# A change to a kernel

A Trainium2 kernel in raw Bass. Each change is traced through the code before it is run; then its result is given, and at the end why.

## The inputs

From the reference program:

~~~python
D_MODEL = 2048
BATCH = 1
SEQ = 256
DEPTH = 1
SSM_WIDTH = D_MODEL // 2
SSM_GROUP = 16
SSM_GROUPS = SSM_WIDTH // SSM_GROUP
SSM_STATE = 64
ATTN_WIDTH = D_MODEL // 2
ATTN_HEADS = 8
ATTN_HEAD_DIM = ATTN_WIDTH // ATTN_HEADS // 2
ROPE_THETA = 10000.0
Q_BLOCK = 128
IN_WIDTH = SSM_WIDTH + 3 * ATTN_WIDTH + 2 * D_MODEL
N_GROUPS = 4
EXPERTS_PER_GROUP = 8
N_EXPERTS = N_GROUPS * EXPERTS_PER_GROUP
TOP_K = 2
D_FF_EXPERT = D_MODEL // 4
MOE_BLOCK = 128
NORM_EPS = 1e-6
SUBLN_EPS = 1e-5
kernel_name = "hybrid_s5_diffattn_hmoe_block"
~~~

The reference program's inputs, by name, type and shape:

~~~text
x: float32 [1, 256, 2048]
positions: int32 [1, 256]
norm1_w: float32 [1, 2048]
w_in: float32 [1, 2048, 8192]
ssm_lambda_re: float32 [1, 64, 64]
ssm_lambda_im: float32 [1, 64, 64]
ssm_log_dt: float32 [1, 64]
ssm_b_re: float32 [1, 64, 64, 16]
ssm_b_im: float32 [1, 64, 64, 16]
ssm_c_re: float32 [1, 64, 16, 64]
ssm_c_im: float32 [1, 64, 16, 64]
ssm_d: float32 [1, 1024]
ssm_glu_w: float32 [1, 1024, 1024]
ssm_glu_b: float32 [1, 1024]
attn_lambda_q1: float32 [1, 64]
attn_lambda_k1: float32 [1, 64]
attn_lambda_q2: float32 [1, 64]
attn_lambda_k2: float32 [1, 64]
attn_subln_w: float32 [1, 128]
w_proj_ssm: float32 [1, 1024, 2048]
w_proj_attn: float32 [1, 1024, 2048]
w_out: float32 [1, 2048, 2048]
norm2_w: float32 [1, 2048]
router_group_w: float32 [1, 2048, 4]
router_expert_w: float32 [1, 2048, 32]
expert_w_gate: float32 [1, 32, 2048, 512]
expert_w_up: float32 [1, 32, 2048, 512]
expert_w_down: float32 [1, 32, 512, 2048]
final_norm_w: float32 [2048]
~~~

## The kernel

This version passes the check below. Parts that the changes do not touch are left out, as marked.

~~~python
from contextlib import ExitStack
import concourse.bass as bass
from concourse import mybir
F32 = mybir.dt.float32
F32R = mybir.dt.float32r
I32 = mybir.dt.int32
U32 = mybir.dt.uint32
ALU = mybir.AluOpType
ACT = mybir.ActivationFunctionType
AX = mybir.AxisListType
P = 128
D = 2048
T = 256
TT = T // P
KT = D // P
W = 1024
WK = W // P
BLK = 512
CH = 8
CHF = CH * BLK
HK = CH // 2
# ... lines 22 to 27 stand in the diff
NJ = T // L
NQ = 4
QP = PR // NQ
H, HD = 8, 64
NG, EPG, NE = 4, 8, 32
# ... lines 33 to 48 left out
def bc(ap, axis, n):
    a = ap.unsqueeze(axis)
    s = list(a.shape)
    s[axis] = n
    return a.to_broadcast(s)
class Steps:
    def __init__(self, eng, sem):
        self.eng, self.sem, self.n = eng, sem, 0
    def __call__(self, ins):
        ins.then_inc(self.sem, 1)
        self.n += 1
        self.eng.wait_ge(self.sem, self.n)
def hybrid_block(nc, a, out, upto=99, dbg=None):
    ctx = ExitStack()
    with ctx:
# ... lines 64 to 68 left out
        def short(name, size):
            return nc.alloc_sbuf_tensor_at(name + "_r", [P, size], F32R, offset=place[name])
        def sem(name):
            return ctx.enter_context(nc.semaphore(name))
        ring = sb("ring", [P, DENSE_SLOTS * CHF])
        s3 = sb("s3", [P, CHF])
        r45 = sb("r45", [P, 2 * CHF])
        xa = sb("xa", [P, TT * D])
        ht = sb("ht", [P, KT * T])
# ... lines 78 to 80 left out
        sml = sb("sml", [P, 2048])
        par = sb("par", [P, 1056])
        bcw = sb("bcw", [P, 2048])
        rw = sb("rw", [P, KT * (NG + NE)])
        wp = sb("wp", [P, G * SM])
        ident = sb("ident", [P, P])
        mask = sb("mask", [P, 2 * P])
        ang = sb("ang", [P, 4 * 96])
# ... lines 89 to 94 stand in the diff
            t, c = (ring, c) if c < DENSE_SLOTS else (s3, 0) if c == 3 else (r45, c - 4)
            return t[:, c * CHF:(c + 1) * CHF]
        x_t = xa[:].rearrange("p (t d) -> p t d", t=TT)
        h_t = z[:, 0:TT * D].rearrange("p (t d) -> p t d", t=TT)
        hT = ht[:].rearrange("p (k t) -> p k t", k=KT)
        z_t = z[:].rearrange("p (t c) -> p t c", t=TT)
        bp = xa[:, 0:2048].rearrange("p (c q i m) -> p c q i m", c=2, q=QP, i=L)
        tq = xa[:, 2048:4096].rearrange("p (i x) -> p i x", i=L)
        up = xa[:, 2048:4096].rearrange("p (g i m) -> p g i m", g=16, i=L)
# ... lines 104 to 111 left out
        yp = ypk[:].rearrange("p (i x) -> p i x", i=L)
        st_j = st[:].rearrange("p (j c q) -> p j c q", c=2, q=PR)
        yg = st[:, 0:2048].rearrange("p (t c) -> p t c", t=TT)
# ... lines 115 to 136 left out
        qk = z_t[:, :, W:3 * W]
# ... lines 138 to 141 left out
        am = r45[:, 6144:6656]
        aT = r45[:, 6656:7168]
        sc8 = r45[:, 7168:7232]
        oa = xa[:, 0:2048].rearrange("p (t c) -> p t c", t=TT)
# ... lines 146 to 151 stand in the diff
        def pieces(base, rows):
            v = [z_r[:, 4096 * i + base:4096 * i + base + rows * T].rearrange("p (k t) -> p k t", k=rows) for i in range(2)]
            return [v[k // rows][:, k % rows] for k in range(2 * rows)], [v[n // (rows // 2)][:, 2 * (n % (rows // 2)):2 * (n % (rows // 2)) + 2]
                                                                         for n in range(rows)]
        yT_lo, yT_lo2 = pieces(0, 4)
        oT_lo, oT_lo2 = pieces(3 * W, 4)
        mT_lo, mT_lo2 = pieces(W, 8)
        def hi_slot(hc):
# ... lines 160 to 166 stand in the diff
        gu = z[:, 4096:5120].rearrange("p (c f) -> p c f", c=2)
        ys = z[:, 5120:7168].rearrange("p (n d) -> p n d", n=4)
        xg = z[:, 7168:7680]
        aTe = z[:, 7680:7808].rearrange("p (k s) -> p k s", k=FK)
# ... lines 171 to 178 left out
        cmp48 = bcw[0:1, 0:MAXI * NE].rearrange("p (i e) -> p i e", i=MAXI)
# ... lines 180 to 185 left out
        sela = ht[:, 1344:1408].rearrange("p (t s) -> p t s", t=TT)
        rem = ang[:, 0:4].rearrange("p (t k) -> p t k", t=TT)
        gw = ang[:, 4:8].rearrange("p (t k) -> p t k", t=TT)
        tabf = ang[0:1, 96:96 + 1 + MAXI]
# ... lines 190 to 206 stand in the diff
        PE_QK = 21
        PE_ROUND = 22
        LO_A0 = 2 + 4 + 4 * NQ + NQ + 8 + 2 * 6
        def blocks_of(wap, kt_total):
            return wap.rearrange("(p k) n -> p k n", k=kt_total)
        win = blocks_of(a["w_in"][0], KT)
# ... lines 213 to 215 left out
        wout = blocks_of(a["w_out"][0], KT)
        x_d = a["x"][0].rearrange("(t p) d -> p t d", p=P)
        out_d = out[0].rearrange("(t p) d -> p t d", p=P)
        def chunk3(c):
            return slot(c).rearrange("p (k n) -> p k n", k=CH)
        dense = []
        for n in range(2):
            dense.append(glu[:, :, n * BLK:(n + 1) * BLK])
        for n in range(4):
            dense.append(wps[:, :, n * BLK:(n + 1) * BLK])
            dense.append(wpa[:, :, n * BLK:(n + 1) * BLK])
        for n in range(4):
# ... lines 228 to 251 stand in the diff
            def expert_chunks(e):
                for name in ("expert_w_gate", "expert_w_up"):
                    w = a[name][0, e].rearrange("e (p k) n -> p (e k) n", k=KT)
                    for c in range(2):
                        yield w[:, c * CH:(c + 1) * CH, :], "k"
# ... lines 257 to 259 left out
            def fill(c, src, kind):
                s_ = EXP_SLOT[c]
                dst = chunk3(s_) if kind == "k" else slot(s_).rearrange("p (k n) -> p k n", k=2)
                sp.dma_start(dst, src).then_inc(full[s_], 16)
            for c, (src, kind) in enumerate(expert_chunks(bass.ds(0, 1))):
                if c == 0:
                    sp.wait_ge(S["mT_ps"], 1)
                elif c == 3:
                    sp.wait_ge(S["half_used"], N_HALF - 2)
                elif c == 4:
                    sp.wait_ge(S["half_used"], N_HALF)
                else:
                    sp.wait_ge(S["chunk_used"], N_DENSE - (3 - c if c < 3 else 0))
                fill(c, src, kind)
            sp.wait_ge(S["tab_ok"], 1)
            n_items = sp.value_load(tab[:, 0:1], min_val=1, max_val=MAXI)
            with sp.If(n_items > 1):
                with sp.Fori(1, n_items) as i:
                    e = sp.value_load(tab[:, bass.ds(i + 1, 1)], min_val=0, max_val=NE - 1)
                    for c, (src, kind) in enumerate(expert_chunks(bass.ds(e, 1))):
                        sp.wait_ge(S["item_chunk"], i * 6 + c - 5)
                        fill(c, src, kind)
            for t in range(TT):
                sp.wait_ge(S["out_ok"], t + 1)
                sp.dma_start(out_d[:, t, :], x_t[:, t, :]).then_inc(S["out_in"], 16)
            sp.wait_ge(S["out_in"], 16 * TT)
        @block.scalar
        def _(act):
            steps = Steps(act, S["act"])
            act.dma_start(w1c, a["norm1_w"][0].rearrange("(p k) -> p k", k=KT)).then_inc(S["norms_in"], 16)
            act.dma_start(w2c, a["norm2_w"][0].rearrange("(p k) -> p k", k=KT)).then_inc(S["norms_in"], 16)
            for n, name in enumerate(("ssm_lambda_re", "ssm_lambda_im")):
                src = a[name][0].rearrange("(g q r h) p -> q g r (h p)", g=4, q=NQ, h=2)
                for q in range(NQ):
                    act.dma_start(p32[q * 8:(q + 1) * 8, n * P:(n + 1) * P], src[q]).then_inc(S["lam_in"], 16)
            src = a["ssm_log_dt"][0].rearrange("(g q r h) -> q g r h", g=4, q=NQ, h=2)
            for q in range(NQ):
                act.dma_start(dt32[q * 8:(q + 1) * 8, :], src[q]).then_inc(S["dt_in"], 16)
            act.dma_start(invf[:], a["inv_freq"].partition_broadcast(P)).then_inc(S["consts_in"], 16)
            with nc.allow_non_contiguous_dma(reason="256 positions, one per partition"):
                act.dma_start(posi[:], a["positions"][0].rearrange("(t p) -> p t", p=P)).then_inc(S["consts_in"], 16)
            for n, name in enumerate(("q1", "k1", "q2", "k2")):
                act.dma_start(lamw[:, n * 64:(n + 1) * 64],
                              a[f"attn_lambda_{name}"][0].partition_broadcast(P)).then_inc(S["consts_in"], 16)
            act.dma_start(subw[:], a["attn_subln_w"][0].partition_broadcast(P)).then_inc(S["consts_in"], 16)
            act.wait_ge(S["x_in"], 32)
            for t in range(TT):
# ... lines 307 to 312 stand in the diff
            act.activation(mag, nr, ACT.Exp).then_inc(S["mag_done"], 1)
            act.wait_ge(S["lsum_ok"], 1)
            act.activation(lamv[:, 2:4], lamv[:, 0:2], ACT.Exp).then_inc(S["lexp_ok"], 1)
            act.wait_ge(S["arg_done"], 2)
# ... lines 317 to 319 left out
            def a_job(out_, cols, func=ACT.Copy):
                n = aj[0]
                aj[0] += 1
                act.wait_ge(S["a_ready"], n + 1)
                act.activation(out_, pb[6 + n % 2][:, 0:cols] if len(out_.shape) == 2 else out_x(out_, n, cols),
                               func).then_inc(S["a_free"], 1)
# ... lines 326 to 332 left out
            def block_out(b):
                for t in range(TT):
                    act.wait_ge(S["blk_ready"], 2 * b + t + 1)
# ... lines 336 to 341 left out
                    act.activation(dst, pb[2 * (b % 2) + t][:], ACT.Copy if b < 8 else ACT.Sigmoid).then_inc(S["blk_free"], 1)
# ... lines 343 to 350 left out
            def stage_c(q):
# ... lines 352 to 354 left out
                act.wait_ge(S["a_ready"], n + 1)
                aj[0] += 1
                act.activation(yp.rearrange("p i (g m) -> p g i m", g=16)[:, 4 * q:4 * q + 4],
                               pb[6 + n % 2][:].rearrange("p (g i m) -> p g i m", g=4, i=L),
                               ACT.Copy).then_inc(S["a_free"], 1)
            def exps(r):
# ... lines 361 to 363 left out
                    act.wait_ge(S["am_ok"], r)
                for c in range(2):
                    for h in range(nh):
                        act.activation(ex[:, c, h * K:(h + 1) * K], sm_[:, c, h * K:(h + 1) * K], ACT.Exp,
# ... lines 368 to 375 stand in the diff
                    act.wait_ge(S["y2_ok"], 1)
                elif hc >= 8:
                    act.wait_ge(S["half_used"], hc - 3)
                act.activation(r45_r[:, hi_slot(hc)], ring[:, raw_half(hc)], ACT.Copy).then_inc(S["hi_ok"], 1)
            def round_out(r):
                nh = 4 if r < 2 else 2
                a_job(aT, BLK)
                t = 0 if r < 2 else 1
                h0 = 4 * r if r < 2 else 2 * (r - 2)
# ... lines 385 to 392 stand in the diff
                    u_out()
                if c in PE_A:
                    stage_a(PE_A.index(c))
                if c in PE_C:
                    stage_c(PE_C.index(c))
                if c == PE_QK:
                    for n in range(8):
# ... lines 400 to 409 stand in the diff
                    act.wait_ge(S["gel_in"], 1)
                    act.activation(r45[:, 2048:4096], r45[:, 0:2048], ACT.Sigmoid, scale=GELU_S).then_inc(S["gel_sig"], 1)
            for n in range(4):
                a_job(oT_hi[:, 2 * n:2 * n + 2].rearrange("p k t -> p (k t)"), BLK)
            for n in range(4):
# ... lines 415 to 421 stand in the diff
            high(5)
            for n in range(4):
                a_job(yT_hi[:, 2 * n:2 * n + 2].rearrange("p k t -> p (k t)"), BLK)
            for hc in range(6, 24):
                high(hc)
            for n in range(8):
                a_job(mT_hi[:, 2 * n:2 * n + 2].rearrange("p k t -> p (k t)"), BLK)
            for hc in range(24, N_HALF):
                high(hc)
# ... lines 431 to 438 left out
            act.activation(xg, pb[0][:], ACT.Copy).then_inc(S["xg_sb"], 1)
# ... lines 440 to 442 left out
            with act.Fori(0, n_items) as i:
                act.wait_ge(S["gate_ps"], i + 1)
                act.activation(gu[:, 0], pb[2][:], ACT.Copy).then_inc(S["gate_sb"], 1)
                act.wait_ge(S["xt_ps"], i + 1)
                act.wait_ge(S["xg_ps"], i + 2)
                act.activation(xg, pb[0][:], ACT.Copy).then_inc(S["xg_sb"], 1)
                act.wait_ge(S["sum_ps"], i + 1)
                act.activation(sge, pb[4][:, 0:P], ACT.Sigmoid).then_inc(S["sig_ok"], 1)
                act.wait_ge(S["sc_ps"], i * 8 + 1)
                for n in range(4):
                    act.wait_ge(S["dn_ps"], i * 4 + n + 1)
                    act.activation(ys[:, n], pb[5 + n % 2][:], ACT.Copy).then_inc(S["dn_sb"], 1)
            act.wait_ge(S["moe_ok"], 1)
            for t in range(TT):
                act.activation(h2[:, t, :], x_t[:, t, :], ACT.Square, accum_out=ss[:, t:t + 1]).then_inc(S["fss_done"], 1)
            act.wait_ge(S["froot_done"], 1)
            act.activation(ss[:, 4:6], ss[:, 2:4], ACT.Sqrt).then_inc(S["fss_done"], 1)
        @block.gpsimd
        def _(pool):
            steps = Steps(pool, S["pool"])
            steps(pool.memset(ident[:], 0.0))
            pool.affine_select(out=ident[:], in_=ident[:], compare_op=ALU.not_equal, fill=1.0, base=0,
                               pattern=[[-1, P]], channel_multiplier=1).then_inc(S["ident_ok"], 1)
            for n, name in enumerate(("ssm_c_re", "ssm_c_im")):
                for g in range(4):
                    s_ = a[name][0, 16 * g:16 * g + 16].rearrange("(q h) m p -> h q m p", h=2)
                    for h in range(2):
                        pool.dma_start(cn[:, n, g, h * 64:(h + 1) * 64], s_[h]).then_inc(S["c_in"], 16)
# ... lines 471 to 478 stand in the diff
            pool.affine_select(out=mask[:, P:2 * P], in_=mask[:, P:2 * P], compare_op=ALU.is_ge, fill=NEG, base=0,
# ... lines 480 to 510 stand in the diff
                               pattern=[[1, P]], channel_multiplier=-1)
            pool.iota(iota, pattern=[[0, 4], [1, CAP]], base=0, channel_multiplier=0, allow_small_or_imprecise_dtypes=True)
            pool.iota(thr, pattern=[[CAP, 8]], base=0, channel_multiplier=0, allow_small_or_imprecise_dtypes=True)
            steps(pool.iota(i48, pattern=[[1, MAXI], [0, NE]], base=0, channel_multiplier=0, allow_small_or_imprecise_dtypes=True))
            pool.sem_inc(S["iota_ok"], 1)
            pool.wait_ge(S["tab_ok"], 1)
            pool.dma_start(bcw[:], a["final_norm_w"].partition_broadcast(P)).then_inc(S["fw_in"], 16)
            pool.wait_ge(S["fw_in"], 16)
        @block.vector
        def _(v):
            steps = Steps(v, S["dve"])
            vj = [0]
            def v_bank():
                n = vj[0]
                vj[0] += 1
                v.wait_ge(S["v_ready"], n + 1)
                return pb[4 + n % 2]
            v.wait_ge(S["dt_in"], 64)
            v.tensor_copy(p32[:, 2 * P:3 * P].rearrange("p (h s) -> p h s", h=2), bc(dt32, 2, 64)).then_inc(S["dt_spread"], 1)
# ... lines 530 to 533 left out
            for t in range(TT):
                ins = v.tensor_scalar(h_t[:, t, :], x_t[:, t, :], ss[:, 6 + t:7 + t], None, ALU.mult)
                ins.then_inc(S["h_done"], 1) if t == 0 else ins.then_inc(S["h_done"], 1)
            bank = v_bank()
            v.tensor_copy(lam3, bank[:, 0:96]).then_inc(S["v_free"], 1)
# ... lines 539 to 550 stand in the diff
            v.tensor_tensor(ang[:, 0:32], li, dt_, ALU.mult)
            v.wait_ge(S["consts_in"], 16 * 7)
            steps(v.tensor_copy(posf[:], posi[:]))
            for t in range(TT):
# ... lines 555 to 558 left out
            v.sem_inc(S["lsum_ok"], 1)
            kf, r_ = ang[:, 192:288], ang[:, 96:192]
            steps(v.tensor_scalar(kf, ang[:, 0:96], INV_2PI, ROUND, ALU.mult, ALU.add))
            steps(v.tensor_scalar(kf, kf, ROUND, None, ALU.subtract))
# ... lines 563 to 600 left out
            v.wait_ge(S["a_free"], 2)
# ... lines 602 to 645 left out
            for q in range(NQ):
# ... lines 647 to 652 left out
                v.sem_inc(S["bp_ok"], 1)
                bank = v_bank()
# ... lines 655 to 657 left out
                v.sem_inc(S["wp_ok"], 1)
                for c in range(2):
                    bank = v_bank()
                    src = bank[:].rearrange("p (q h j) -> p q h j", q=QP, h=2)
# ... lines 662 to 694 left out
            for part in range(2):
                v.wait_ge(S["blk_free"], 8 + 4 * part)
                for t in range(TT):
                    src = z_t[:, t, (part + 1) * W:(part + 2) * W].rearrange("p (h a d) -> p h a d", a=2, d=32)
# ... lines 699 to 707 left out
            v.wait_ge(S["bp_used"], NQ)
# ... lines 709 to 716 left out
            v.wait_ge(S["ca_used"], NQ)
            v.wait_ge(S["mask_ok"], 1)
            exps = [0, 8, 16, 20, 24, 28, 32]
            amw = [33 + 2 * r for r in range(7)]
            for r in range(6):
# ... lines 722 to 725 left out
                for c in range(2):
                    bank = v_bank()
                    v.tensor_tensor(sm_[:, c].rearrange("p (h k) -> p h k", h=nh),
                                    bank[:].rearrange("p (h k) -> p h k", h=nh), bc(mk, 1, nh), ALU.add).then_inc(S["v_free"], 1)
                v.wait_ge(S["v_free"], vj[0])
# ... lines 731 to 741 left out
                if r:
                    v.wait_ge(S["a_free"], amw[r])
# ... lines 744 to 747 left out
            v.wait_ge(S["a_free"], amw[6] + 1)
# ... lines 749 to 757 left out
            for t in range(TT):
                steps(v.tensor_tensor(oa4[:, t], oa4[:, t], bc(sc8[:, 40 + 8 * t:48 + 8 * t], 2, P), ALU.mult))
                steps(v.tensor_tensor(oa4[:, t], oa4[:, t], bc(subw[:], 1, H), ALU.mult))
            v.sem_inc(S["oa_ok"], 1)
# ... lines 762 to 769 stand in the diff
            steps(v.tensor_tensor(g0, g0, yg, ALU.mult))
            v.sem_inc(S["gel_in"], 1)
            v.wait_ge(S["gel_sig"], 1)
            steps(v.tensor_tensor(yg, yg, g1, ALU.mult))
            v.sem_inc(S["gelu_ok"], 1)
            lo = [0, 0]
            def low(n):
                for _ in range(n):
                    hc = lo[0]
                    lo[0] += 1
                    v.wait_ge(S["hi_ok"], hc + 1)
                    v.tensor_tensor(ring_r[:, raw_half(hc)], ring[:, raw_half(hc)], r45_r[:, hi_slot(hc)].bitcast(F32),
                                    ALU.subtract).then_inc(S["lo_ok"], 1)
            def low_x(hi, lo2, n_banks):
                for n in range(n_banks):
                    m = LO_A0 + lo[1]
                    lo[1] += 1
# ... lines 787 to 803 stand in the diff
            steps(v.tensor_tensor(yg, yg, g0, ALU.mult))
            v.sem_inc(S["y2_ok"], 1)
            low_x(yT_hi, yT_lo2, 4)
            low(1)
            for n in range(4):
                low(2)
                for t in range(TT):
                    gs = gs_t[:, t, n * BLK:(n + 1) * BLK]
                    v.wait_ge(S["blk_ready"], 37 + 4 * n + t)
                    steps(v.tensor_tensor(gs, gs, pb[t][:], ALU.mult))
                    v.sem_inc(S["out_free"], 1)
                low(2)
                for t in range(TT):
                    gs = gs_t[:, t, n * BLK:(n + 1) * BLK]
                    ga = ga_t[:, t, n * BLK:(n + 1) * BLK]
                    v.wait_ge(S["blk_ready"], 39 + 4 * n + t)
                    steps(v.tensor_tensor(ga, ga, pb[2 + t][:], ALU.mult))
                    v.sem_inc(S["out_free"], 1)
# ... lines 822 to 825 left out
            for n in range(4):
                low(4 if n < 3 else 2)
                for t in range(TT):
                    v.wait_ge(S["blk_ready"], 53 + 2 * n + t)
                    xs = x_t[:, t, n * BLK:(n + 1) * BLK]
                    steps(v.tensor_tensor(xs, xs, pb[2 * (n % 2) + t][:], ALU.add))
                    v.sem_inc(S["out_free"], 1)
# ... lines 833 to 841 left out
            for n in range(8):
                bank = v_bank()
                v.tensor_tensor(hT[:, 2 * n:2 * n + 2], bank[:].rearrange("p (k t) -> p k t", k=2),
                                bc(w2c[:, 2 * n:2 * n + 2], 2, T), ALU.mult).then_inc(S["v_free"], 1)
            v.wait_ge(S["v_free"], vj[0])
# ... lines 847 to 915 left out
            istep = S["istep"]
# ... lines 917 to 931 left out
            v.sem_inc(S["sc_free"], 1)
            with v.Fori(0, n_items) as i:
# ... lines 934 to 942 left out
                v.wait_ge(istep, i * 3 + 3)
                v.wait_ge(S["xg_ps"], i + 1)
                selection().then_inc(istep, 1)
                v.wait_ge(istep, i * 3 + 4)
# ... lines 947 to 950 left out
                v.tensor_copy(swt, pb[5][:, 0:T]).then_inc(S["swt_sb"], 1)
# ... lines 952 to 955 left out
                v.tensor_tensor(sge, sge, pb[4][:, 0:P], ALU.mult).then_inc(S["si_ok"], 1)
                v.wait_ge(S["si_ok"], i + 1)
                v.tensor_tensor(aTf, sge, pb[4][:, P:2 * P], ALU.mult).then_inc(S["at_ok"], 1)
                for n in range(4):
                    for t in range(TT):
                        m = 2 * n + t
                        v.wait_ge(S["sc_ps"], i * 8 + m + 2)
                        xs = x_t[:, t, n * BLK:(n + 1) * BLK]
                        v.tensor_tensor(xs, xs, pb[(7, 1)[m % 2]][:], ALU.add).then_inc(S["sc_free"], 1)
            v.wait_ge(S["sc_free"], n_items * 8 + 1)
            v.sem_inc(S["moe_ok"], 1)
            v.wait_ge(S["fss_done"], 2)
            steps(v.tensor_scalar(ss[:, 2:4], ss[:, 0:2], 1.0 / D, NORM_EPS, ALU.mult, ALU.add))
            v.sem_inc(S["froot_done"], 1)
            v.wait_ge(S["fss_done"], 3)
            steps(v.reciprocal(ss[:, 6:8], ss[:, 4:6]))
            v.wait_ge(S["fw_in"], 16)
            for t in range(TT):
                v.scalar_tensor_tensor(x_t[:, t, :], x_t[:, t, :], ss[:, 6 + t:7 + t], bcw[:],
                                       ALU.mult, ALU.mult).then_inc(S["out_ok"], 1)
        @block.tensor
        def _(pe):
            vj, aj = [0], [0]
            def v_bank():
                n = vj[0]
                vj[0] += 1
                if n >= 2:
                    pe.wait_ge(S["v_free"], n - 1)
                return pb[4 + n % 2]
            def a_bank():
                n = aj[0]
                aj[0] += 1
                if n >= 2:
                    pe.wait_ge(S["a_free"], n - 1)
                return pb[6 + n % 2]
            pe.wait_ge(S["ident_ok"], 1)
            pe.wait_ge(S["lam_in"], 16 * 8)
            pe.wait_ge(S["dt_spread"], 1)
            bank = v_bank()
            for n in range(3):
                ins = pe.transpose(bank[:, 32 * n:32 * n + 32], p32[:, n * P:(n + 1) * P], ident[0:32, 0:32])
            ins.then_inc(S["v_ready"], 1)
            pe.wait_ge(S["h_done"], 2)
            hs = h_t.rearrange("p t (d k) -> p t d k", k=KT)
            for n in range(8):
                bank = v_bank()
                for k in range(2):
                    for t in range(TT):
                        ins = pe.transpose(bank[:, (2 * k + t) * P:(2 * k + t + 1) * P], hs[:, t, :, 2 * n + k], ident[:])
                ins.then_inc(S["v_ready"], 1)
            pe.wait_ge(S["c_in"], 16 * 16)
            for c in range(2):
                bank = a_bank()
                for g in range(4):
# ... lines 1010 to 1032 stand in the diff
                    bank = a_bank()
                    for g in range(4):
                        ins = pe.transpose(bank[:, g * P:(g + 1) * P], up[:, 4 * n + g].rearrange("p i m -> p (i m)"), ident[:])
                    ins.then_inc(S["a_ready"], 1)
                pe.wait_ge(S["a_ready"], aj[0])
                pe.sem_inc(S["ut_ok"], 1)
                pe.wait_ge(S["cbd_ok"], 1)
            def stage_a(q):
                pe.wait_ge(S["bp_ok"], q + 1)
                for n in range(4):
                    bank = a_bank()
# ... lines 1044 to 1047 left out
                    ins.then_inc(S["a_ready"], 1)
                bank = v_bank()
# ... lines 1050 to 1054 left out
                ins.then_inc(S["v_ready"], 1)
                pe.wait_ge(S["v_ready"], vj[0])
                pe.sem_inc(S["bp_used"], 1)
                pe.wait_ge(S["a_free"], aj[0])
                for c in range(2):
                    bank = v_bank()
# ... lines 1061 to 1064 left out
                    ins.then_inc(S["v_ready"], 1)
                pe.wait_ge(S["v_ready"], vj[0])
                pe.sem_inc(S["s_used"], 1)
            def stage_c(q):
                pe.wait_ge(S["sbd_ok"], 1)
                pe.wait_ge(S["tq_in"], 16 * L * (q + 1))
                pe.wait_ge(S["ca_ok"], q + 1)
                bank = a_bank()
# ... lines 1073 to 1086 left out
                ins.then_inc(S["a_ready"], 1)
                pe.wait_ge(S["a_ready"], aj[0])
                pe.sem_inc(S["ca_used"], 1)
                pe.sem_inc(S["tq_used"], 1)
                if q == NQ - 1:
                    pe.wait_ge(S["a_free"], aj[0])
                    pe.sem_inc(S["yp_ok"], 1)
            def qk_turn():
                pe.wait_ge(S["qk_rot"], 1)
                for n in range(8):
                    bank = a_bank()
# ... lines 1098 to 1101 left out
                    ins.then_inc(S["a_ready"], 1)
                pe.wait_ge(S["a_free"], aj[0])
            def scores(r):
# ... lines 1105 to 1107 left out
                for c in range(2):
                    bank = v_bank()
# ... lines 1110 to 1113 left out
                    ins.then_inc(S["v_ready"], 1)
            def round_(r):
# ... lines 1116 to 1120 left out
                bank = a_bank()
                for n in range(4):
                    ins = pe.transpose(bank[:, n * P:(n + 1) * P], am[:, n * P:(n + 1) * P], ident[:])
                ins.then_inc(S["a_ready"], 1)
                pe.wait_ge(S["a_free"], aj[0])
                bank = a_bank()
# ... lines 1127 to 1132 left out
                ins.then_inc(S["a_ready"], 1)
            lo = [0]
            def turn(src, nk):
                sv = src.rearrange("p t (c k) -> p t c k", k=nk)
                for n in range(nk // 2):
                    bank = a_bank()
                    if lo[0] >= 2:
                        pe.wait_ge(S["alo_ok"], lo[0] - 1)
# ... lines 1141 to 1144 left out
                    ins.then_inc(S["a_ready"], 1)
            def half_product(hc, hi, low_, kt0, b0, first, last):
                pe.wait_ge(S["lo_ok"], hc + 1)
                w_hi = r45_r[:, hi_slot(hc)].rearrange("p (k n) -> p k n", k=HK)
                w_lo = ring_r[:, raw_half(hc)].rearrange("p (k n) -> p k n", k=HK)
                for kk in range(HK):
                    for t in range(TT):
                        x_hi = hi[:, kt0 + kk, t * P:(t + 1) * P]
                        x_lo = low_[kt0 + kk][:, t * P:(t + 1) * P]
                        for j, (x_, w_) in enumerate(((x_hi, w_hi), (x_hi, w_lo), (x_lo, w_hi))):
                            ins = pe.matmul(pb[b0 + t][:], x_, w_[:, kk, :], start=(first and kk == 0 and j == 0),
                                            stop=(last and kk == HK - 1 and j == 2))
                        if last and kk == HK - 1:
# ... lines 1158 to 1164 stand in the diff
                    u_turn()
                if c in PE_A:
                    stage_a(PE_A.index(c))
                if c in PE_C:
                    stage_c(PE_C.index(c))
# ... lines 1170 to 1172 left out
                if 0 <= c - PE_ROUND < 6:
                    round_(c - PE_ROUND)
            pe.wait_ge(S["oa_ok"], 1)
            turn(oa, WK)
            pe.wait_ge(S["a_ready"], aj[0])
# ... lines 1178 to 1181 left out
            pe.wait_ge(S["alo_ok"], lo[0])
            hc = 0
            for n in range(2):
                pe.wait_ge(S["blk_free"], 30 + 2 * n)
# ... lines 1186 to 1188 left out
                pe.wait_ge(S["blk_ready"], 32 + 2 * n + 2)
                pe.sem_inc(S["half_used"], 1)
                pe.sem_inc(S["chunk_used"], 1)
            pe.wait_ge(S["y2_ok"], 1)
            turn(yg, WK)
            pe.wait_ge(S["alo_ok"], lo[0])
            br = 36
            for n in range(4):
                for hi, low_, b0 in ((yT_hi, yT_lo, 0), (oT_hi, oT_lo, 2)):
                    pe.wait_ge(S["out_free"], 4 if n == 0 else 4 + 4 * (n - 1) + b0 + 2)
# ... lines 1199 to 1202 left out
                    pe.wait_ge(S["blk_ready"], br)
                    pe.sem_inc(S["half_used"], 1)
                    pe.sem_inc(S["chunk_used"], 1)
            pe.wait_ge(S["mrg_ok"], 1)
            turn(gs_t, KT)
            pe.wait_ge(S["a_ready"], aj[0])
            pe.sem_inc(S["mT_ps"], 1)
            pe.wait_ge(S["alo_ok"], lo[0])
            for n in range(4):
                b0 = 2 * (n % 2)
                pe.wait_ge(S["out_free"], 20 if n < 2 else 20 + 2 * (n - 1))
                for c in range(4):
                    half_product(hc, mT_hi, mT_lo, c * HK, b0, c == 0, c == 3)
                    hc += 1
                    if c == 1:
                        pe.wait_ge(S["half_used"], hc)
                        pe.sem_inc(S["chunk_used"], 1)
                pe.wait_ge(S["blk_ready"], 52 + 2 * n + 2)
                pe.sem_inc(S["half_used"], 1)
                pe.sem_inc(S["chunk_used"], 1)
            pe.wait_ge(S["h2_ok"], 1)
            for n in range(8):
                bank = v_bank()
# ... lines 1226 to 1228 left out
                ins.then_inc(S["v_ready"], 1)
            pe.wait_ge(S["h2T_ok"], 1)
            pe.wait_ge(S["rw_in"], 32)
# ... lines 1232 to 1260 left out
            pe.sem_inc(S["sc_ps"], 1)
            with pe.Fori(0, n_items) as i:
                pe.wait_ge(S["xt_sb"], i + 1)
                for part in range(2):
                    pe.wait_ge(S[("gate_sb", "up_sb")[part]], i + 1)
                    for c in range(2):
                        s_ = EXP_SLOT[2 * part + c]
                        pe.wait_ge(full[s_], i * 16 + 16 * (FILLS[s_] + 1))
                        wv = chunk3(s_)
                        for kk in range(CH):
                            kt = c * CH + kk
# ... lines 1272 to 1294 left out
                for c in (4, 5):
                    s_ = EXP_SLOT[c]
                    pe.wait_ge(full[s_], i * 16 + 16 * (FILLS[s_] + 1))
                pe.wait_ge(S["at_ok"], i + 1)
                for n in range(4):
                    if n >= 2:
                        pe.wait_ge(S["dn_sb"], i * 4 + n - 1)
                    for k in range(FK):
                        wv = slot(EXP_SLOT[4 + k // 2]).rearrange("p (k n) -> p k n", k=2)
# ... lines 1304 to 1307 left out
                pe.sem_inc(S["item_chunk"], 2)
# ... lines 1309 to 1332 left out
~~~

## The check

Each version is built for the chip and then run in the instruction-level simulator with its race detector on. The run must end, and the outputs must be finite and agree with the reference within bounds. A version can fail by a data race, a semaphore race, a deadlock, NaN or inf, wrong values, a read of memory that it has not written, or a refusal by the build. The simulator fills memory that was never written with NaN and refuses most reads of bytes that still belong to an earlier tile.

## Change 1, to the kernel above

~~~diff
--- before.py
+++ after.py
@@ -22,6 +22,9 @@
 HF = HK * BLK
 SLOTS = 6
 DENSE_SLOTS = 3
+PK = 2
+PF = PK * BLK
+RAW, HIS = 6, 4
 G, SP_, SM = 64, 64, 16
 PR = G // 2
 L = 8
@@ -89,6 +92,7 @@
         ring_r = short("ring", DENSE_SLOTS * CHF)
         r45_r = short("r45", 2 * CHF)
         ht_r, z_r = short("ht", KT * T), short("z", TT * 4096)
+        bcw_r = short("bcw", 2048)
         ypk_r, sml_r = short("ypk", 2048), short("sml", 2048)
         pb = [ctx.enter_context(nc.psum_tensor(f"pb{i}", [P, BLK], F32)) for i in range(8)]
         def slot(c):
@@ -146,6 +150,22 @@
         osq = xa[:, 2048:4096].rearrange("p (t c) -> p t c", t=TT)
         gs_t = s3[:].rearrange("p (t c) -> p t c", t=TT)
         ga_t = z_t[:, :, W:3 * W]
+        HTL = DENSE_SLOTS * CHF - 2048
+        def raw_piece(p):
+            r = p % RAW
+            o_ = (r if r < 4 else r + HIS) * PF
+            return slice(o_, o_ + PF)
+        def hi_piece(p):
+            o_ = (4 + p % HIS) * PF
+            return slice(o_, o_ + PF)
+        def low_h(n):
+            if n < 4:
+                return bcw_r[:, n * BLK:(n + 1) * BLK], bcw[:, n * BLK:(n + 1) * BLK]
+            o_ = HTL + (n - 4) * BLK
+            return ring_r[:, o_:o_ + BLK], ring[:, o_:o_ + BLK]
+        hT_lo = [low_h(kt // 2)[0][:, (kt % 2) * T:(kt % 2 + 1) * T] for kt in range(KT)]
+        d_b = sml[:, 0:W]
+        glu_bb = wp[:, 0:W]
         yT_hi = ypk_r[:].rearrange("p (k t) -> p k t", k=WK)
         oT_hi = sml_r[:].rearrange("p (k t) -> p k t", k=WK)
         mT_hi = ht_r[:].rearrange("p (k t) -> p k t", k=KT)
@@ -160,7 +180,7 @@
             i = 2 + hc % 2 if hc < 6 else (hc + 2) % 4
             return slice(i * HF, (i + 1) * HF)
         def raw_half(hc):
-            k = N_WIN + hc // 2
+            k = hc // 2
             o_ = (k % DENSE_SLOTS) * CHF + (hc % 2) * HF
             return slice(o_, o_ + HF)
         h2 = h_t
@@ -190,17 +210,19 @@
         tab = ang[0:1, 160:160 + 1 + MAXI].bitcast(I32)
         rwv = rw[:].rearrange("p (k e) -> p k e", k=KT)
         S = {n: sem(n) for n in (
-            "x_in norms_in lam_in dt_in b_in c_in consts_in bc_in rw_in ident_ok mask_ok st0_ok "
+            "x_in norms_in lam_in dt_in b_in c_in consts_in rw_in ident_ok mask_ok st0_ok "
             "ss_done root_done h_done dve act pool pe_params "
-            "v_ready v_free a_ready a_free hT_ok chunk_used blk_ready blk_free out_free dt_spread "
+            "v_ready v_free a_ready a_free chunk_used blk_ready blk_free out_free dt_spread "
             "dt_done mag_done arg_done sin_done lamx_in_done apow_done bp_ok bp_used bt_ok ct_ok cbd_ok "
             "uqkv_done up_ok uj_in ut_ok wp_ok s_used tq_zero tq_in tq_used ca_ok ca_used sbd_ok yp_ok yp_in "
             "gel_in gel_sig gelu_ok qk_rot qkT_ok nmx_ok ex_ok am_ok aT_ok aT_used o_ok osq_ok ort_ok oa_ok gates_ok "
             "glu_pre glu_sig y2_ok yT_ok oT_ok y2T_ok mrg_ok mT_ok x_again x2_ok scan cbd_zero sbd_zero "
             "lsum_ok lexp_ok mT_ps xfree ss2_done root2_done h2_ok h2T_ok lg_ps gex_in gex_ok pex_ok m_ok cnt_ps tab_ok iota_ok fw_in "
             "sel_ok xg_ps xg_sb xt_ps xt_sb gate_ps gate_sb up_ps up_sb sum_ps sig_ok swr_ok swt_ps swt_sb at_ok dn_ps dn_sb "
-            "hi_ok lo_ok half_used alo_ok si_ok istep sc_ps sc_free item_chunk moe_ok fss_done froot_done out_ok out_in").split()}
+            "piece_used whi_ok wlo_ok hx_ok hl_ok d_in gb_in hi_ok lo_ok half_used alo_ok si_ok istep sc_ps sc_free item_chunk moe_ok fss_done froot_done out_ok out_in").split()}
         full = [sem(f"slot{i}_full") for i in range(SLOTS)]
+        first_full = [sem(f"first_half{i}_full") for i in range(2)]
+        w_full = [sem(f"piece{i}_full") for i in range(RAW)]
         block = ctx.enter_context(nc.Block())
         PE_A = (5, 7, 9, 11)
         PE_C = (17, 18, 19, 20)
@@ -228,24 +250,60 @@
             for c in range(2):
                 dense.append(wout[:, c * CH:(c + 1) * CH, n * BLK:(n + 1) * BLK])
         N_WIN = 32
-        N_DENSE = N_WIN + len(dense)
+        N_PIECE = N_WIN * CH // PK
+        PPC = CH // PK
+        N_DENSE = len(dense)
         N_HALF = 2 * len(dense)
-        EXP_SLOT = (3, 2, 0, 5, 4, 1)
-        FILLS = [len(range(s, N_DENSE, DENSE_SLOTS)) for s in range(DENSE_SLOTS)] + [0, 0, 0]
+        EXP_SLOT = (3, 0, 1, 5, 4, 2)
+        FILLS = [len(range(s, N_DENSE, DENSE_SLOTS)) - (s == 0) for s in range(DENSE_SLOTS)] + [0, 0, 0]
         @block.sync
         def _(sp):
             for t in range(TT):
                 sp.dma_start(x_t[:, t, :], x_d[:, t, :]).then_inc(S["x_in"], 16)
+            for p in range(N_PIECE):
+                if p >= RAW:
+                    sp.wait_ge(S["piece_used"], p - RAW + 1)
+                b, c = p // (2 * PPC), p % (2 * PPC)
+                sp.dma_start(ring[:, raw_piece(p)].rearrange("p (k n) -> p k n", k=PK),
+                             win[:, c * PK:(c + 1) * PK, b * BLK:(b + 1) * BLK]).then_inc(w_full[p % RAW], 16)
+                if p == 4 * PPC + RAW + 1:
+                    sp.wait_ge(S["blk_free"], 4)
+                    sp.wait_ge(S["a_free"], 2)
+                    sp.wait_ge(S["lsum_ok"], 1)
+                    for f in range(4):
+                        for t in range(TT):
+                            sp.dma_start(yp[32 * f + 16 * t:32 * f + 16 * t + 16],
+                                         z_t[:, t, f * 256:(f + 1) * 256]).then_inc(S["uj_in"], 16)
+                for q in range(NQ):
+                    if p == ((PE_A[3] + 1) if q == 0 else (PE_C[q - 1] + 1)) * PPC + RAW:
+                        if q == 0:
+                            sp.wait_ge(S["tq_zero"], 1)
+                            sp.wait_ge(S["wp_ok"], NQ)
+                            sp.wait_ge(S["bp_ok"], NQ)
+                            sp.dma_start(d_b, a["ssm_d"][0].partition_broadcast(P)).then_inc(S["d_in"], 16)
+                        else:
+                            sp.wait_ge(S["tq_used"], q)
+                        for i in range(L):
+                            sp.dma_start(tq[0:SM * (i + 1), i, :],
+                                         wp[SM * (L - 1 - i):P, q * 256:(q + 1) * 256]).then_inc(S["tq_in"], 16)
+                if p == (PE_C[3] + 1) * PPC + RAW:
+                    sp.wait_ge(S["yp_ok"], 1)
+                    for f in range(4):
+                        for t in range(TT):
+                            sp.dma_start(yg[:, t, f * 256:(f + 1) * 256],
+                                         yp[32 * f + 16 * t:32 * f + 16 * t + 16]).then_inc(S["yp_in"], 16)
+                    sp.wait_ge(S["tq_in"], 16 * L * NQ)
+                    sp.dma_start(glu_bb, a["ssm_glu_b"][0].partition_broadcast(P)).then_inc(S["gb_in"], 16)
+            sp.wait_ge(S["piece_used"], N_PIECE)
             for k in range(N_DENSE):
                 if k >= DENSE_SLOTS:
                     sp.wait_ge(S["chunk_used"], k - DENSE_SLOTS + 1)
-                if k < N_WIN:
-                    b, c = k // 2, k % 2
-                    src = win[:, c * CH:(c + 1) * CH, b * BLK:(b + 1) * BLK]
+                if k == 0:
+                    for c in range(2):
+                        sp.dma_start(chunk3(0)[:, c * HK:(c + 1) * HK], dense[0][:, c * HK:(c + 1) * HK]).then_inc(first_full[c], 16)
                 else:
-                    src = dense[k - N_WIN]
-                sp.dma_start(chunk3(k % DENSE_SLOTS), src).then_inc(full[k % DENSE_SLOTS], 16)
-                if k == 42:
+                    sp.dma_start(chunk3(k % DENSE_SLOTS), dense[k]).then_inc(full[k % DENSE_SLOTS], 16)
+                if k == 10:
                     sp.wait_ge(S["xfree"], 1)
                     for t in range(TT):
                         sp.dma_start(x_t[:, t, :], x_d[:, t, :]).then_inc(S["x_again"], 16)
@@ -307,6 +365,18 @@
                 act.activation(h_t[:, t, :], x_t[:, t, :], ACT.Square, accum_out=ss[:, t:t + 1]).then_inc(S["ss_done"], 1)
             act.wait_ge(S["root_done"], 1)
             act.activation(ss[:, 4:6], ss[:, 2:4], ACT.Sqrt).then_inc(S["ss_done"], 1)
+            def high_w(p):
+                if p >= N_PIECE:
+                    return
+                act.wait_ge(w_full[p % RAW], 16 * (p // RAW + 1))
+                if p >= HIS:
+                    act.wait_ge(S["piece_used"], p - HIS + 1)
+                act.activation(ring_r[:, hi_piece(p)], ring[:, raw_piece(p)], ACT.Copy).then_inc(S["whi_ok"], 1)
+            for p in range(HIS):
+                high_w(p)
+            for n in range(8):
+                act.wait_ge(S["v_free"], n + 2)
+                act.activation(ht_r[:, n * BLK:(n + 1) * BLK], low_h(n)[1], ACT.Copy).then_inc(S["hx_ok"], 1)
             act.wait_ge(S["pe_params"], 1)
             act.activation(dt_, ldt, ACT.Exp).then_inc(S["dt_done"], 1)
             act.wait_ge(S["arg_done"], 1)
@@ -368,8 +438,11 @@
                                        bias=sc8[:, 8 + c * 4 + h:9 + c * 4 + h], scale=SCALE,
                                        accum_out=sc8[:, 16 + c * 4 + h:17 + c * 4 + h]).then_inc(S["ex_ok"], 1)
             def high(hc):
-                k = N_WIN + hc // 2
-                act.wait_ge(full[k % DENSE_SLOTS], 16 * (k // DENSE_SLOTS + 1))
+                k = hc // 2
+                if k == 0:
+                    act.wait_ge(first_full[hc], 16)
+                else:
+                    act.wait_ge(full[k % DENSE_SLOTS], 16 * (k // DENSE_SLOTS + (k % DENSE_SLOTS > 0)))
                 if 2 <= hc < 6:
                     act.wait_ge(S["half_used"], hc - 1)
                 elif 6 <= hc < 8:
@@ -385,8 +458,11 @@
                 a_job(oa[:, t, h0 * P:(h0 + nh) * P], nh * P)
             for c in range(N_WIN):
                 r = c - PE_ROUND
+                high_w(PPC * (c + 1))
                 if 0 <= r < 6:
                     exps(r)
+                for p in range(1, PPC):
+                    high_w(PPC * (c + 1) + p)
                 if c % 2:
                     block_out(c // 2)
                 if c == PE_A[0]:
@@ -400,10 +476,6 @@
                         a_job(qkT[:, 2 * n:2 * n + 2].rearrange("p h t -> p (h t)"), BLK)
                 if 0 <= r < 6:
                     round_out(r)
-                if c == PE_ROUND + 8:
-                    act.wait_ge(S["oa_ok"], 1)
-                    high(0)
-                    high(1)
                 if c == PE_ROUND + 6:
                     act.wait_ge(S["osq_ok"], 1)
                     act.activation(sc8[:, 40:56], sc8[:, 24:40], ACT.Sqrt).then_inc(S["ort_ok"], 1)
@@ -415,7 +487,7 @@
                 if n == 0:
                     act.wait_ge(S["yp_in"], 16 * 8)
                 a_job(yT_hi[:, 2 * n:2 * n + 2].rearrange("p k t -> p (k t)"), BLK)
-            for hc in (2, 3, 4):
+            for hc in range(5):
                 high(hc)
             act.wait_ge(S["glu_pre"], 1)
             act.activation(r45[:, 0:2048], r45[:, 0:2048], ACT.Sigmoid).then_inc(S["glu_sig"], 1)
@@ -471,8 +543,6 @@
             for n, name in enumerate(("ssm_b_re", "ssm_b_im")):
                 pool.dma_start(braw[:, n].rearrange("p g q m -> p (g q) m"),
                               a[name][0].rearrange("(q h) p m -> (h p) q m", h=2)).then_inc(S["b_in"], 16)
-            pool.dma_start(bcw[:, 0:W], a["ssm_d"][0].partition_broadcast(P)).then_inc(S["bc_in"], 16)
-            pool.dma_start(bcw[:, W:2 * W], a["ssm_glu_b"][0].partition_broadcast(P)).then_inc(S["bc_in"], 16)
             pool.dma_start(rwv[:, :, 0:NG], a["router_group_w"][0].rearrange("(p k) e -> p k e", k=KT)).then_inc(S["rw_in"], 16)
             pool.dma_start(rwv[:, :, NG:NG + NE], a["router_expert_w"][0].rearrange("(p k) e -> p k e", k=KT)).then_inc(S["rw_in"], 16)
             steps(pool.memset(mask[:], 0.0))
@@ -480,31 +550,19 @@
                                pattern=[[-1, P]], channel_multiplier=1).then_inc(S["mask_ok"], 1)
             pool.memset(r45[:, 2048:4096], 0.0).then_inc(S["cbd_zero"], 1)
             pool.memset(st_j[:, 0], 0.0).then_inc(S["st0_ok"], 1)
-            pool.wait_ge(S["blk_free"], 4)
-            pool.wait_ge(S["a_free"], 2)
-            pool.wait_ge(S["lsum_ok"], 1)
-            for f in range(4):
-                for t in range(TT):
-                    pool.dma_start(yp[32 * f + 16 * t:32 * f + 16 * t + 16],
-                                   z_t[:, t, f * 256:(f + 1) * 256]).then_inc(S["uj_in"], 16)
-            pool.wait_ge(S["uj_in"], 16 * 8)
-            pool.wait_ge(S["h_done"], 2)
-            pool.tensor_copy(up, yp.rearrange("p i (g m) -> p g i m", g=16)).then_inc(S["up_ok"], 1)
-            pool.wait_ge(S["ut_ok"], 1)
-            pool.memset(xa[:, 2048:4096], 0.0).then_inc(S["tq_zero"], 1)
-            pool.wait_ge(S["tq_zero"], 1)
-            pool.wait_ge(S["wp_ok"], NQ)
-            for q in range(NQ):
-                if q:
-                    pool.wait_ge(S["tq_used"], q)
-                for i in range(L):
-                    pool.dma_start(tq[0:SM * (i + 1), i, :],
-                                   wp[SM * (L - 1 - i):P, q * 256:(q + 1) * 256]).then_inc(S["tq_in"], 16)
-            pool.wait_ge(S["yp_ok"], 1)
-            for f in range(4):
-                for t in range(TT):
-                    pool.dma_start(yg[:, t, f * 256:(f + 1) * 256],
-                                   yp[32 * f + 16 * t:32 * f + 16 * t + 16]).then_inc(S["yp_in"], 16)
+            def low_w(p):
+                pool.wait_ge(S["whi_ok"], p + 1)
+                pool.tensor_tensor(ring_r[:, raw_piece(p)], ring[:, raw_piece(p)], ring_r[:, hi_piece(p)].bitcast(F32),
+                                   ALU.subtract).then_inc(S["wlo_ok"], 1)
+            for p in range(N_PIECE):
+                low_w(p)
+                if p == PPC * (PE_A[0] + 1) - 1:
+                    pool.wait_ge(S["uj_in"], 16 * 8)
+                    pool.wait_ge(S["h_done"], 2)
+                    pool.tensor_copy(up, yp.rearrange("p i (g m) -> p g i m", g=16)).then_inc(S["up_ok"], 1)
+                if p == PPC * (PE_A[0] + 2) - 1:
+                    pool.wait_ge(S["ut_ok"], 1)
+                    pool.memset(xa[:, 2048:4096], 0.0).then_inc(S["tq_zero"], 1)
             pool.wait_ge(S["x2_ok"], 1)
             steps(pool.memset(yT[:, 0], 1.0))
             pool.affine_select(out=lt, in_=lt, compare_op=ALU.is_gt, fill=0.0, base=0,
@@ -539,12 +597,17 @@
             v.wait_ge(S["v_free"], 1)
             v.sem_inc(S["pe_params"], 1)
             v.wait_ge(S["norms_in"], 32)
+            def low_hT(n):
+                lo_, f = low_h(n)
+                v.wait_ge(S["hx_ok"], n + 1)
+                v.tensor_tensor(lo_, f, ht_r[:, n * BLK:(n + 1) * BLK].bitcast(F32), ALU.subtract).then_inc(S["hl_ok"], 1)
             for n in range(8):
                 bank = v_bank()
-                v.tensor_tensor(hT[:, 2 * n:2 * n + 2], bank[:].rearrange("p (k t) -> p k t", k=2),
+                v.tensor_tensor(low_h(n)[1].rearrange("p (k t) -> p k t", k=2), bank[:].rearrange("p (k t) -> p k t", k=2),
                                 bc(w1c[:, 2 * n:2 * n + 2], 2, T), ALU.mult).then_inc(S["v_free"], 1)
-            v.wait_ge(S["v_free"], 9)
-            v.sem_inc(S["hT_ok"], 1)
+                if n:
+                    low_hT(n - 1)
+            low_hT(7)
             v.wait_ge(S["dt_done"], 1)
             steps(v.tensor_tensor(nr, lr, dt_, ALU.mult))
             v.sem_inc(S["arg_done"], 1)
@@ -762,8 +825,8 @@
             g0 = r45[:, 0:2048].rearrange("p (t c) -> p t c", t=TT)
             g1 = r45[:, 2048:4096].rearrange("p (t c) -> p t c", t=TT)
             v.wait_ge(S["yp_in"], 16 * 8)
-            v.wait_ge(S["bc_in"], 32)
-            steps(v.tensor_tensor(g0, z_t[:, :, 0:W], bc(bcw[:, 0:W], 1, TT), ALU.mult))
+            v.wait_ge(S["d_in"], 16)
+            steps(v.tensor_tensor(g0, z_t[:, :, 0:W], bc(d_b, 1, TT), ALU.mult))
             steps(v.tensor_tensor(yg, yg, g0, ALU.add))
             steps(v.tensor_tensor(g0, yg, yg, ALU.mult))
             steps(v.tensor_scalar(g0, g0, GELU_C, 1.0, ALU.mult, ALU.add))
@@ -787,17 +850,17 @@
                     v.wait_ge(S["a_free"], m + 1)
                     v.tensor_tensor(lo2[n], pb[6 + m % 2][:].rearrange("p (k t) -> p k t", k=2),
                                     hi[:, 2 * n:2 * n + 2].bitcast(F32), ALU.subtract).then_inc(S["alo_ok"], 1)
-            low(2)
             low_x(oT_hi, oT_lo2, 4)
             low_x(yT_hi, yT_lo2, 4)
-            low(2)
+            low(4)
+            v.wait_ge(S["gb_in"], 16)
             for n in range(2):
                 if n == 1:
                     low(1)
                 for t in range(TT):
                     v.wait_ge(S["blk_ready"], 33 + 2 * n + t)
                     v.tensor_tensor(g0[:, t, n * BLK:(n + 1) * BLK], pb[2 * n + t][:],
-                                    bcw[:, W + n * BLK:W + (n + 1) * BLK], ALU.add).then_inc(S["out_free"], 1)
+                                    glu_bb[:, n * BLK:(n + 1) * BLK], ALU.add).then_inc(S["out_free"], 1)
             v.wait_ge(S["out_free"], 4)
             v.sem_inc(S["glu_pre"], 1)
             v.wait_ge(S["glu_sig"], 1)
@@ -1010,23 +1073,29 @@
                     ins = pe.transpose(bank[:, g * P:(g + 1) * P], cn[:, c, g, :], ident[:])
                 ins.then_inc(S["a_ready"], 1)
             def w_in_chunk(k):
-                b, c, s_ = k // 2, k % 2, k % DENSE_SLOTS
+                b, c = k // 2, k % 2
                 b0 = 2 * (b % 2)
                 if c == 0 and b >= 2:
                     pe.wait_ge(S["blk_free"], 2 * (b - 1))
-                pe.wait_ge(full[s_], 16 * (k // DENSE_SLOTS + 1))
-                wv = chunk3(s_)
-                for kk in range(CH):
-                    for t in range(TT):
-                        ins = pe.matmul(pb[b0 + t][:], hT[:, c * CH + kk, t * P:(t + 1) * P], wv[:, kk, :],
-                                        start=(c == 0 and kk == 0), stop=(c == 1 and kk == CH - 1))
-                        if c == 1 and kk == CH - 1:
-                            ins.then_inc(S["blk_ready"], 1)
-                if c == 0:
-                    ins.then_inc(S["chunk_used"], 1)
-                else:
+                for p in range(PPC * k, PPC * (k + 1)):
+                    pe.wait_ge(S["wlo_ok"], p + 1)
+                    w_hi = ring_r[:, hi_piece(p)].rearrange("p (k n) -> p k n", k=PK)
+                    w_lo = ring_r[:, raw_piece(p)].rearrange("p (k n) -> p k n", k=PK)
+                    for kk in range(PK):
+                        kt = PK * (p % (2 * PPC)) + kk
+                        for t in range(TT):
+                            x_hi = ht_r[:, kt * T + t * P:kt * T + (t + 1) * P]
+                            x_lo = hT_lo[kt][:, t * P:(t + 1) * P]
+                            for j, (x_, w_) in enumerate(((x_hi, w_hi), (x_hi, w_lo), (x_lo, w_hi))):
+                                ins = pe.matmul(pb[b0 + t][:], x_, w_[:, kk, :], start=(kt == 0 and j == 0),
+                                                stop=(kt == KT - 1 and j == 2))
+                            if kt == KT - 1:
+                                ins.then_inc(S["blk_ready"], 1)
+                    if kt < KT - 1:
+                        ins.then_inc(S["piece_used"], 1)
+                if c == 1:
                     pe.wait_ge(S["blk_ready"], 2 * b + 2)
-                    pe.sem_inc(S["chunk_used"], 1)
+                    pe.sem_inc(S["piece_used"], 1)
             def u_turn():
                 pe.wait_ge(S["up_ok"], 1)
                 for n in range(4):
@@ -1158,7 +1227,7 @@
                             ins.then_inc(S["blk_ready"], 1)
                 if not last:
                     ins.then_inc(S["half_used"], 1)
-            pe.wait_ge(S["hT_ok"], 1)
+            pe.wait_ge(S["hl_ok"], 8)
             for c in range(N_WIN):
                 w_in_chunk(c)
                 if c == PE_A[0]:
~~~

### Trace

1. The diff, in order.
- Constants PK=2, PF=1024, RAW=6, HIS=4.
- View bcw_r over bcw.
- Views raw_piece, hi_piece, low_h and hT_lo over ring and bcw; d_b over sml[0:1024]; glu_bb over wp.
- raw_half drops the N_WIN offset.
- Semaphores bc_in and hT_ok go; piece_used, whi_ok, wlo_ok, hx_ok, hl_ok, d_in, gb_in, first_full[2] and w_full[6] come.
- N_DENSE, EXP_SLOT and FILLS change.
- SP loads 128 pieces and takes over the pool's uj, tq and yp DMAs plus the d and glu_b loads.
- ACT gains high_w and the ht_r copies; high(0) and high(1) move later.
- Pool gains low_w.
- DVE gains low_hT and changes its bias sources.
- PE does w_in as three F32R products.

2. Do the ring regions overlap? Ring is 3*4096 = 12288 floats. Raw slots 0..3 cover 0..4095. Hi slots 4..7 cover 4096..8191. Raw slots 4 and 5 use r+4 = 8 and 9, so 8192..10239. HTL = 10240, and four 512-wide pieces end at 12287. They are disjoint. low_h for n<4 fills bcw 0..2047 exactly. No tensor grows. The name `bcw_r` uses place["bcw"], and the sb("bcw") call comes earlier.

3. The x split. DVE writes low_h(n)[1] and brings v_free to n+2 (lam3 gave 1). ACT `wait_ge(S["v_free"], n + 2)`, then writes ht_r. DVE `wait_ge(S["hx_ok"], n + 1)` and subtracts in place. For n=0: v_free 2, hx_ok 1, hl_ok 1. For n=7: v_free 9, hx_ok 8, hl_ok 8. DVE reads its own earlier output only after a round trip through ACT, so the same-engine read hazard the Trainium skill describes on the VectorE page is covered by a semaphore. PE waits hl_ok 8. Could ACT be stuck earlier in high_w(0..3)? Those wait only for w_full 16 from unconditional loads. The old bcw[0:2048] DMAs from the pool are removed, so they cannot overwrite hT_lo. The fw_in DMA and cmp48 come after the routing.

4. Piece indexing. SP: p=0 is block 0, k 0..1; p=13 is block 1, c=5, k 10..11; p=127 is block 15, k 14..15. PE: chunk k covers pieces 4k..4k+3, kt = 2*(p%8)+kk, which agrees. start is at kt=0, j=0 per bank; stop is at kt=15, j=2. x_hi at kt*256+t*128 matches ACT's copy of (k t); hT_lo[kt] is half kt%2 of low_h(kt//2). Each bank keeps one accumulation group, so has_written is cleared once per group.

5. Are the piece_used counts right? Pieces with p%8<7 increment on their last matmul, 7 per block; the eighth comes after `wait_ge(S["blk_ready"], 2 * b + 2)` by sem_inc. That is 8 per block and 128 in all, in order, because matmuls complete in order. Piece 6 overwrites raw slot 0 after piece_used 1. Hi piece 4 overwrites hi slot 0 after piece_used 1. w_full[0] for piece 6 needs 32; its DMA is issued after PE used piece 0, hence after ACT passed 16, so no two DMAs in flight share a semaphore.

6. ACT/PE/pool cycle? ACT in iteration c handles pieces 4c+4..4c+7; the last needs piece_used 4c+4, which is chunk c finished. PE chunk c needs wlo_ok up to 4c+4, from pieces ACT handled in iteration c-1. The extra stages on PE follow chunk c, and ACT serves them after high_w. exps(r) sits after the first piece, needing only piece_used 4c+1, and PE's scores precede that chunk's completion or follow work ACT has already drained. At c=31 high_w returns. No cycle appears.

7. Pool waits. After low_w(23) it waits uj_in 128; SP issues these at p = 16+6+1 = 23, having piece_used 18 and waiting blk_free 4 (blocks 0 and 1, ACT iteration 3), a_free 2 and lsum_ok. PE needs up_ok after chunk 5, whose wlo_ok 24 is already given. ACT needs piece 24..27 in c=5, which SP loads after the uj issues. After low_w(27) pool waits ut_ok; u_turn needs ACT's u_out, reached after high_w(27) and piece_used 24, which chunk 5 gives before u_turn. This drains.

8. SP's tq DMAs. q=0 at p=48+6=54: piece_used 49 means PE is in chunk 12, past stage_a(3); tq_zero, wp_ok 4 and bp_ok 4 come from pool and DVE. ACT at c=12 may stall on piece 55, but the printed part of the DVE's wp work uses only v banks already produced. q=1 at p=72+6=78: piece_used 73 is past stage_c(0), so tq_used 1 holds. q=3 at p=86 likewise. Stage_c(q) waits tq_in 128*(q+1), and the next group is issued only after tq_used, so counts do not mix. yp_in at p=90 has piece_used 85, past stage_c(3). glu_bb overwrites wp after tq_in 512, so all DMA reads of wp have landed. DVE waits gb_in 16 before reading.

9. d_b in sml[0:1024]. It is read in the g0 product after d_in 16. oT_hi aliases it, but ACT writes oT_hi only after gel_in, which DVE raises after that product. Who used sml before p=54? Those definitions are left out. The waits on bp_ok and wp_ok suggest a B-side operand; cn and braw would take 1024 floats each. Whether a C-side table read later in the ca work lies there cannot be read from the printed lines.

10. Dense part. `piece_used` 128 precedes it, so slot 2 may cover hT_lo. Dense 0 goes in two halves of 2048 floats, matching raw_half(0) and (1). full[0] for k=3: 16*(1+0)=16, its first fill; full[1] for k=1: 16; k=17 in slot 2: 16*6. FILLS = 5, 6, 6. Expert c=1 goes to slot 0 after chunk_used 16 (k=15 used), c=2 to slot 1 after 17, c=5 to slot 2 after 18. `k == 10` equals 42-32.

11. high(0..4) now run after the yT_hi jobs. high(2) waits half_used 1. DVE low(4): hc 0 and 1 free PE's first pair, PE gives half_used 1 and 2, then ACT gives hi 2 and 3. high(4) waits half_used 3, from PE hc=2 after lo_ok 3. r45 halves 2 and 3 hold am and aT, finished by oa_ok, which precedes gel_in. This drains.

12. Legality. Pool tensor_tensor is SBUF only, with no PSUM operand. It writes F32R; the Trainium skill does not say GpSimd may not. The sync DMAs carry no cast: dtypes are F32 both sides. Semaphores come to about 149 of the 256 on the core, of which some are reserved.

13. Forecast: no fault found in the printed lines. The riskiest new access is the d_b DMA over sml, closed in front by the wp_ok and bp_ok waits as far as visible and behind by gel_in; the next is the in-place pool subtraction, closed by whi_ok and wlo_ok. A pass is expected, with a race on sml as the main remaining risk.

Verdict before the run: it passes the check (chance of passing: 80 in 100).

### Result

The version passed the check.

## Why change 1 passed

A near version failed with a semaphore race:

~~~text
SemaphoreRace: Activation (I-1153) waits for semaphore $219 first_in >= 16, which can be met by SP (I-373) (incremented it to 16) and also by SP (I-374) (incremented it to 32): on hardware the wait may pass after either.
~~~

From that version to this one:

~~~diff
--- before.py
+++ after.py
@@ -220,6 +220,7 @@
             "lsum_ok lexp_ok mT_ps xfree ss2_done root2_done h2_ok h2T_ok lg_ps gex_in gex_ok pex_ok m_ok cnt_ps tab_ok iota_ok fw_in "
             "sel_ok xg_ps xg_sb xt_ps xt_sb gate_ps gate_sb up_ps up_sb sum_ps sig_ok swr_ok swt_ps swt_sb at_ok dn_ps dn_sb "
-            "piece_used whi_ok wlo_ok hx_ok hl_ok first_in d_in gb_in hi_ok lo_ok half_used alo_ok si_ok istep sc_ps sc_free item_chunk moe_ok fss_done froot_done out_ok out_in").split()}
+            "piece_used whi_ok wlo_ok hx_ok hl_ok d_in gb_in hi_ok lo_ok half_used alo_ok si_ok istep sc_ps sc_free item_chunk moe_ok fss_done froot_done out_ok out_in").split()}
         full = [sem(f"slot{i}_full") for i in range(SLOTS)]
+        first_full = [sem(f"first_half{i}_full") for i in range(2)]
         w_full = [sem(f"piece{i}_full") for i in range(RAW)]
         block = ctx.enter_context(nc.Block())
@@ -300,5 +301,5 @@
                 if k == 0:
                     for c in range(2):
-                        sp.dma_start(chunk3(0)[:, c * HK:(c + 1) * HK], dense[0][:, c * HK:(c + 1) * HK]).then_inc(S["first_in"], 16)
+                        sp.dma_start(chunk3(0)[:, c * HK:(c + 1) * HK], dense[0][:, c * HK:(c + 1) * HK]).then_inc(first_full[c], 16)
                 else:
                     sp.dma_start(chunk3(k % DENSE_SLOTS), dense[k]).then_inc(full[k % DENSE_SLOTS], 16)
@@ -440,5 +441,5 @@
                 k = hc // 2
                 if k == 0:
-                    act.wait_ge(S["first_in"], 16 * (hc + 1))
+                    act.wait_ge(first_full[hc], 16)
                 else:
                     act.wait_ge(full[k % DENSE_SLOTS], 16 * (k // DENSE_SLOTS + (k % DENSE_SLOTS > 0)))
~~~

The easiest place to break is the first dense chunk. SP issues its two halves back to back, with no wait between them, into disjoint parts of ring slot 0. ACT then reads half 0 in `high(0)` and half 1 in `high(1)`. What keeps this right is `.then_inc(first_full[c], 16)` paired with `act.wait_ge(first_full[hc], 16)`: each semaphore has one DMA, so 16 can mean only that half.

The near version gave both DMAs `first_in` and waited for `16 * (hc + 1)`. Its message names exactly this: the Activation wait for `first_in >= 16` can be met by SP (I-373) or SP (I-374). The second wait, for 32, needs both DMAs and is not named.

The DMA page states the same rule for the chip: with two DMAs in flight on one semaphore, increments of the second can fill the count of the first, so each in-flight buffer needs its own semaphore.

The piece loads keep the rule by another route. `w_full[p % RAW]` is shared by pieces p and p+6, but before issuing the later one SP waits for `piece_used` to reach p + 1, which the code writes as `p - RAW + 1` in the later piece's own index. By then ACT has waited for piece p and PE has used it. `gb_in` counts a single DMA, and a wait that gathers several, such as `yp_in` for all eight, asks for the full total.

The trace in hindsight. The forecast was right. Step 5 decided the streamed part, applying the in-flight rule to `w_full`. Step 10 reached the first dense chunk but checked only extents and fills; it never asked which DMA meets each `first_full` wait, the place where the near version failed.

Step 11 is false in "r45 halves 2 and 3 hold am and aT": halves are 2048 floats, and am (6144 to 6655) and aT (6656 to 7167) both lie in half 3. The `oa_ok` ordering it used still stands.

Steps 6, 8 and 9 leaned partly on left-out lines: the scores placement, the DVE's wp work, and earlier users of sml, where the sizes for cn and braw were inferred. The pass settles the sml doubt for the simulator only.

To carry over. When a change splits one load into several DMAs issued back to back and consumed one by one, check that each partial wait has a semaphore that no other in-flight DMA increments, unless that increment is ordered after the wait or after the increments the wait counts.
